# A change to a kernel

A Trainium2 kernel in raw Bass. Each change is traced through the code before it is run; then its result is given, and at the end why.

## The inputs

From the reference program:

~~~python
D_MODEL = 2048
BATCH = 1
SEQ = 512
DEPTH = 1
DEC_BATCH = 8
DEC_SEQ = 1
PAST_LEN = 1024
PAGE_SIZE = 128
MIX_WIDTH = D_MODEL
HEAD_DIM = 128
SB_HEADS = (MIX_WIDTH // 2) // HEAD_DIM
CM_DIM = 128
CM_HEADS = (MIX_WIDTH - SB_HEADS * HEAD_DIM) // CM_DIM
SB_W = SB_HEADS * HEAD_DIM
CM_W = CM_HEADS * CM_DIM
IN_W = 3 * SB_W + 2 * CM_W
CHUNK = 128
Q_BLOCK = 128
D_FF = ((8 * D_MODEL // 3 + 255) // 256) * 256
PLE_DIM = 256
EPS = 1e-6
SB_SCALE = 1.0 / math.sqrt(HEAD_DIM)
SB_BIAS_MIN = 2.0
SB_BIAS_MAX = 8.0
kernel_name = "hymba_stickbreak_chunkmlp_decode_step"
_drawn_inputs = setup_inputs
def setup_inputs(seed: int = 0) -> dict:
    key = jax.random.key(seed)
    ks = jax.random.split(key, 32)
    n_pages = PAST_LEN // PAGE_SIZE
    n_used = DEC_BATCH * n_pages
    n_phys = n_used + max(1, n_used // 4)
    def nrm(k, shape, s):
        return jax.random.normal(k, shape, jnp.float32) * s
    def gain(k, shape):
        return 1.0 + 0.1 * jax.random.normal(k, shape, jnp.float32)
    page_table = jax.random.permutation(ks[4], n_phys)[:n_used].reshape(DEC_BATCH, n_pages).astype(jnp.int32)
    sb_bias = (-jnp.linspace(SB_BIAS_MIN, SB_BIAS_MAX, SB_HEADS, dtype=jnp.float32)[None, :]
               + nrm(ks[25], (DEPTH, SB_HEADS), 0.1))
    return {
        "x_prompt": nrm(ks[0], (BATCH, SEQ, D_MODEL), 1.0),
        "x_sample": nrm(ks[1], (DEC_BATCH, DEC_SEQ, D_MODEL), 1.0),
        "cache_k": nrm(ks[2], (DEPTH, n_phys, PAGE_SIZE, SB_HEADS, HEAD_DIM), 1.0),
        "cache_v": nrm(ks[3], (DEPTH, n_phys, PAGE_SIZE, SB_HEADS, HEAD_DIM), 1.0),
        "page_table": page_table,
        "p_prompt": nrm(ks[5], (DEPTH, BATCH, SEQ, PLE_DIM), 1.0),
        "p_sample": nrm(ks[6], (DEPTH, DEC_BATCH, DEC_SEQ, PLE_DIM), 1.0),
        "g_mix": gain(ks[7], (DEPTH, D_MODEL)),
        "w_in": nrm(ks[8], (DEPTH, D_MODEL, IN_W), D_MODEL ** -0.5),
        "g_q": gain(ks[9], (DEPTH, HEAD_DIM)),
        "g_k": gain(ks[10], (DEPTH, HEAD_DIM)),
        "sb_bias": sb_bias,
        "sgu_ln_g": gain(ks[11], (DEPTH, CM_HEADS, CM_DIM)),
        "sgu_ln_b": nrm(ks[12], (DEPTH, CM_HEADS, CM_DIM), 0.02),
        "w_s": nrm(ks[13], (DEPTH, CM_HEADS, CHUNK, CHUNK), CHUNK ** -0.5),
        "b_s": gain(ks[14], (DEPTH, CM_HEADS, CHUNK)),
        "g_out_sb": gain(ks[15], (DEPTH, SB_W)),
        "g_out_cm": gain(ks[16], (DEPTH, CM_W)),
        "w_out": nrm(ks[17], (DEPTH, MIX_WIDTH, D_MODEL), MIX_WIDTH ** -0.5),
        "g_ffn": gain(ks[18], (DEPTH, D_MODEL)),
        "w_gate": nrm(ks[19], (DEPTH, D_MODEL, D_FF), D_MODEL ** -0.5),
        "w_up": nrm(ks[20], (DEPTH, D_MODEL, D_FF), D_MODEL ** -0.5),
        "w_down": nrm(ks[21], (DEPTH, D_FF, D_MODEL), D_FF ** -0.5),
        "g_ple": gain(ks[22], (DEPTH, D_MODEL)),
        "w_ple_gate": nrm(ks[23], (DEPTH, D_MODEL, D_MODEL), D_MODEL ** -0.5),
        "w_ple_proj": nrm(ks[24], (DEPTH, PLE_DIM, D_MODEL), PLE_DIM ** -0.5),
    }
def setup_inputs(seed=0):
    import zlib
    import numpy as np
    out = dict(_drawn_inputs(seed))
    spreads = {}
    factors = {'sgu_ln_b': 2.908, 'g_ple': 4.359}
    for name, (base, spread) in spreads.items():
        noise = np.random.default_rng([zlib.crc32(name.encode()), seed]).standard_normal(out[name].shape)
        drawn = base * np.exp(spread * noise) if base else spread * noise
        out[name] = __import__('jax').numpy.asarray(drawn.astype(out[name].dtype))
    for name, factor in factors.items():
        out[name] = (out[name] * factor).astype(out[name].dtype)
    return out
~~~

## The kernel

This version passes the check below. Parts that the changes do not touch are left out, as marked.

~~~python
from contextlib import ExitStack
import concourse.bass as bass
from concourse import mybir
F32 = mybir.dt.float32
F32R = mybir.dt.float32r
I32 = mybir.dt.int32
ALU = mybir.AluOpType
ACT = mybir.ActivationFunctionType
P = 128
D_MODEL = 2048
PROMPT = 512
SAMPLES = 8
TOK = PROMPT + SAMPLES
HALF = TOK // 2
HEADS = 8
PAGES = 8
# ... lines 17 to 20 left out
KT = D_MODEL // P
SLOTS = 16
FFN_GROUP = 4
FFN_CHUNKS = D_FF // P // FFN_GROUP
U_MLP = HEADS
# ... lines 26 to 29 left out
U_LOOP = U_FFN + 2 * FFN_GROUP
CHUNK_UNITS = 3 * FFN_GROUP
U_LAST_DOWN = U_LOOP + CHUNK_UNITS * (FFN_CHUNKS - 1)
U_PROJ = U_LAST_DOWN + FFN_GROUP
U_GATE = U_PROJ + 2
# ... lines 35 to 43 left out
def tiles_before(u):
# ... lines 45 to 53 left out
    if u <= U_PROJ:
        return T_LAST_DOWN + 4 * (u - U_LAST_DOWN)
# ... lines 56 to 62 stand in the diff
K_PER = 3
N_PAGES = SAMPLES * PAGES
# ... lines 65 to 68 left out
OFF = {0: 512, 1: 1024, 2: 896}
CELLS = 1280
def k_pages(period):
    if period < K_PERIOD:
        return range(0)
    first = K_PER * (period - K_PERIOD)
    return range(min(first, N_PAGES), min(first + K_PER, N_PAGES))
def build(nc, w_units, x_t, p_t, cache_k, cache_v, page_table, g_mix, g_out, g_ffn, g_ple, g_q, g_k,
          ln_g, ln_b, w_s_t, b_s, sb_bias, w_s00, y_t, k_t, v_t, chunk_v_t):
    q_rows_dram = nc.dram_tensor("q_rows_dram", (SAMPLES, HEADS * P), F32, kind="Internal").ap()
    with ExitStack() as ctx:
        def sb(name, shape, dt=F32, where=ctx):
            return where.enter_context(nc.sbuf_tensor(name, shape, dt))
        def sem(name):
            return ctx.enter_context(nc.semaphore(name))
        x_hi = sb("x_hi", [P, KT, TOK], F32R)
        x_lo = sb("x_lo", [P, KT, TOK], F32R)
# ... lines 86 to 98 stand in the diff
            soft_s = sb("soft_s", [P, PAGES * HEADS], where=early)
# ... lines 100 to 111 stand in the diff
        later = sb("later", [P, P])
# ... lines 113 to 115 left out
        one = sb("one", [P, 1])
        gain_mix = sb("gain_mix", [P, KT])
        gain_out = sb("gain_out", [P, KT])
        gain_ffn = sb("gain_ffn", [P, KT])
# ... lines 120 to 126 left out
        table = sb("table", [1, N_PAGES], I32)
        dot_pad = sb("dot_pad", [P, 1])
        a_s = sb("a_s", [P, 3, PAGES * HEADS])
        x_r = sb("x_r", [P, TOK])
        sq = sb("sq", [P, TOK])
# ... lines 132 to 146 left out
        h_sq = sb("h_sq", [P, 2, TOK])
        h_sum = sb("h_sum", [P, TOK])
# ... lines 149 to 153 left out
        mix_ps = ctx.enter_context(nc.psum_tensor("mix_ps", [P, 512], F32))
        def tile_ps(t):
            return out_ps[:, 2 * (t % 2):2 * (t % 2) + 2, 0:HALF]
        def halves(x):
# ... lines 158 to 169 stand in the diff
        p_in = sem("p_in")
# ... lines 171 to 174 left out
        hi_done = sem("hi_done")
        x_hi_done = sem("x_hi_done")
        sq_done = sem("sq_done")
        gelu_done = sem("gelu_done")
        ln_done = sem("ln_done")
        rstd_done = sem("rstd_done")
        root_done = sem("root_done")
# ... lines 182 to 188 left out
        lo_done = sem("lo_done")
        x_lo_done = sem("x_lo_done")
        sum_done = sem("sum_done")
        out_read = sem("out_read")
        norm_done = sem("norm_done")
# ... lines 194 to 197 left out
        r_done = sem("r_done")
        cm_done = sem("cm_done")
        k_used = sem("k_used")
# ... lines 201 to 208 left out
        act_done = sem("act_done")
# ... lines 210 to 215 stand in the diff
        sb_sum_done = sem("sb_sum_done")
        out_done = sem("out_done")
        x_sum_ready = sem("x_sum_ready")
        ms_ready = sem("ms_ready")
# ... lines 220 to 238 left out
        def reads_before(kind, u):
            return tok_jobs.index((kind, u))
        block = ctx.enter_context(nc.Block())
# ... lines 242 to 252 stand in the diff
                    if b:
                        sp.wait_ge(k_used, HEADS * j)
# ... lines 255 to 271 stand in the diff
                load_unit(u + 2)
                if u == K_PERIOD - 1:
# ... lines 274 to 280 stand in the diff
                    i = (u - U_KV - 2) // 2
                    sp.wait_ge(norm_done, 2 * HEADS + i + 1)
                    sp.dma_start(k_t[i], k_head[:, :]).then_inc(k_out, 16)
                    sp.wait_ge(out_read, U_KV + 2 * i + 2)
                    sp.dma_start(v_t[i], y[:, 1, :]).then_inc(v_out, 16)
                if u == U_KV + 2:
                    sp.wait_ge(cm_done, HEADS)
# ... lines 288 to 306 stand in the diff
                sp.wait_ge(h_final, KT + m + 1)
                sp.dma_start(y_t[:, m, :], h[:, m, :]).then_inc(y_out, 16)
            sp.wait_ge(y_out, 16 * KT)
            sp.wait_ge(k_out, 16 * HEADS)
            sp.wait_ge(v_out, 16 * HEADS)
            sp.wait_ge(chunk_out, 16)
        @block.gpsimd
        def _(pool):
            steps = [0]
            def chained(ins):
                steps[0] += 1
                ins.then_inc(pool_step, 1)
                pool.wait_ge(pool_step, steps[0])
# ... lines 320 to 326 left out
            chained(pool.affine_select(out=causal[:, :], in_=ones[:, :], compare_op=ALU.is_gt, fill=0.0,
# ... lines 328 to 348 stand in the diff
                        pool.wait_ge(q_rows_out, 16)
# ... lines 350 to 352 left out
                    pool.tensor_tensor(acc[:, :].rearrange("p (h d) -> p h d", h=HEADS), values, weights,
                                       ALU.mult).then_inc(v_used, 1)
# ... lines 355 to 364 stand in the diff
                if done is pool_step:
                    chained(ins)
                else:
                    ins.then_inc(done, 1)
                    pool.wait_ge(done, 1)
            jobs = [(LAST_K[j // PAGES] + 2 + j % PAGES * 0.25, "page", j) for j in range(N_PAGES)]
# ... lines 371 to 380 stand in the diff
                elif kind == "mlp":
# ... lines 382 to 387 left out
            for i in range(HEADS):
                add_squares(q[:, i, PROMPT:TOK], sb_r, slice(PROMPT, TOK),
# ... lines 390 to 396 stand in the diff
                             (bias[:, :], sb_bias.to_broadcast([P, HEADS])),
                             (w00[:, :], w_s00.to_broadcast([P, HEADS]))):
                act.dma_start(dst, src).then_inc(consts_in, 16)
            steps = [0]
            def chained(ins):
# ... lines 402 to 415 stand in the diff
                act.wait_ge(x_sum_ready, n + 1)
                act.activation(halves(dst), pair, ACT.Sqrt, bias=eps[:, 0:1], scale=1.0 / features)\
                    .then_inc(root_done, 1)
            def rstd(n):
                act.wait_ge(ms_ready, n + 1)
# ... lines 421 to 424 left out
            def square_head(n, src):
                if n:
                    act.wait_ge(norm_done, n)
                act.activation(sq[:, :], src, ACT.Square).then_inc(sq_done, 1)
            def soften(l, zz, done):
                chained(act.activation(l, zz, ACT.Abs))
                chained(act.activation(l, l, ACT.Exp, scale=-1.0))
                act.activation(l, l, ACT.Ln, bias=one[:, 0:1]).then_inc(done, 1)
            def square_residual(n, k):
# ... lines 434 to 458 stand in the diff
                    act.wait_ge(out_read, t + 1)
                    if i:
                        act.wait_ge(tok_read, reads_before("turn", U_MLP + 2 * i) + 1)
# ... lines 462 to 497 left out
                if u > U_OUT_SB:
                    for k in range(2 * (u - U_OUT_SB - 1), 2 * (u - U_OUT_SB)):
# ... lines 500 to 506 stand in the diff
                    root(2, HEADS * P, sb_r[:, :])
# ... lines 508 to 513 left out
                if u - 1 in SUM_END:
                    b = SUM_END.index(u - 1)
                    act.wait_ge(arg_s_done, b + 1)
                    if b >= 3:
                        act.wait_ge(v_used, PAGES * (b - 2))
                    act.activation(a_s[:, b % 3, :], z_s[:, :], ACT.Exp).then_inc(a_s_done, 1)
            act.wait_ge(out_done, T_FFN)
            for k in range(8, KT):
                if k >= KT - 2:
# ... lines 523 to 529 stand in the diff
                    root(3, D_MODEL, h_r[:, :])
                act.wait_ge(out_read, it * (2 * CHUNK_TILES) + (t + 1))
                act.activation(y_gate[:, :], y_gate[:, :], ACT.Silu).then_inc(silu_done, 1)
                split_w(u + 2, it, 16 * CHUNK_UNITS, 2 * CHUNK_TILES)
                act.wait_ge(act_done, it * (2 * FFN_GROUP) + (n + 1))
# ... lines 535 to 537 left out
            with act.Fori(0, (FFN_CHUNKS - 1) // 2) as it:
                for half in range(2):
                    u0 = U_LOOP + half * CHUNK_UNITS
# ... lines 541 to 545 left out
            for k in range(2):
                act.activation(x_hi[:, k, :], p_raw[:, k, :], ACT.Copy).then_inc(x_hi_done, 1)
            for g in range(FFN_GROUP):
                split_w(U_LAST_DOWN + g + 1)
                for k in range(4 * g, 4 * g + 4):
# ... lines 551 to 557 stand in the diff
            for k in range(2):
# ... lines 559 to 566 left out
        def _(dve):
            count = {}
            def chained(ins, done=vec_step):
                count[done.name] = count.get(done.name, 0) + 1
                ins.then_inc(done, 1)
                dve.wait_ge(done, count[done.name])
            def low_w(u, j, it=0):
                dve.wait_ge(hi_done, it * (4 * CHUNK_UNITS) + (2 * u + j + 1))
                cols = slice(j * 8 * P, (j + 1) * 8 * P)
                dve.tensor_tensor(w_lo[:, u % 2, cols], w_raw[:, u % 2, cols], w_hi[:, u % 2, cols],
                                  ALU.subtract).then_inc(lo_done, 1)
# ... lines 578 to 583 left out
            def add_square(n_sq, k, src, total):
                dve.wait_ge(sq_done, n_sq + k + 1)
                if k == 0:
                    chained(dve.tensor_copy(total, src), sum_done)
                else:
                    chained(dve.tensor_tensor(total, total, src, ALU.add), sum_done)
# ... lines 590 to 596 left out
            def take(t, dst, r):
                dve.wait_ge(out_done, t + 1)
                chained(dve.tensor_tensor(halves(dst), tile_ps(t), halves(r), ALU.mult), out_read)
            def score_page(j):
# ... lines 601 to 611 stand in the diff
                    dve.wait_ge(k_used, HEADS * (j + 1))
                    if b:
                        dve.wait_ge(a_s_done, b)
                    chained(dve.scalar_tensor_tensor(
                        out=z_s[:, :].rearrange("p (g h) -> p g h", h=HEADS),
                        in0=dot_s[:, :].rearrange("p (g h) -> p g h", h=HEADS), scalar=SCALE,
                        in1=bias[:, :].unsqueeze(1).to_broadcast([P, PAGES, HEADS]),
                        op0=ALU.mult, op1=ALU.add), z_s_done)
# ... lines 620 to 667 left out
            def take_turned(n):
                dve.wait_ge(turned, n + 1)
# ... lines 670 to 689 stand in the diff
                if u <= U_OUT:
                    if t > U_KV and t % 2 == 1 and t > U_KV + 2:
                        dve.wait_ge(v_out, 16 * ((t - U_KV - 1) // 2))
                    take(t, y[:, t % 2, :], x_r[:, :])
                else:
                    out_tile(2 * (u - U_OUT) - 1, cm_r if u <= U_OUT_SB else sb_r)
                if u - 1 in REDUCE_END:
                    b = REDUCE_END.index(u - 1)
                    dve.wait_ge(o_s_ready, b + 1)
                    if u - 1 in SUM_END:
                        dve.wait_ge(later_s_ready, SUM_END.index(u - 1) + 1)
                    chained(dve.tensor_copy(q[:, :, PROMPT + b], tok_ps[:, P:P + HEADS]), tok_read)
# ... lines 702 to 709 stand in the diff
                        dve.wait_ge(q_rows_ready, 1)
                        chained(dve.tensor_copy(acc[0:SAMPLES, :], pair_flat[0:SAMPLES, :]), pair_read)
                    else:
                        i = (u - U_MLP - 3) // 2
                        dve.wait_ge(mixed, i + 1)
                        chained(dve.tensor_tensor(
                            o_cm[:, i, 0:PROMPT].rearrange("p (c n) -> p c n", c=4),
                            mix_ps[:, :].rearrange("p (c n) -> p c n", c=4),
                            b_mix[:, i, :].unsqueeze(1).to_broadcast([P, 4, P]), ALU.add), mix_read)
                        dve.wait_ge(gelu_done, 2 * i + 2)
                        chained(dve.tensor_tensor(o_cm[:, i, :], o_cm[:, i, :], ug[:, :], ALU.mult), cm_done)
                    low_w(u + 1, 0)
                    low_w(u + 1, 1)
                    if u < U_KV:
                        i = (u - U_MLP - 1) // 2
                        dve.wait_ge(mean_ready, i + 1)
# ... lines 726 to 729 left out
                elif u <= U_KV:
# ... lines 731 to 733 left out
                    chained(dve.tensor_copy(chunk_v[:, i, :], vg[:, PROMPT:TOK]))
                    chained(dve.tensor_scalar(o_cm[:, i, PROMPT:TOK], vg[:, PROMPT:TOK], w00[:, i:i + 1],
                                              b_mix[:, i, 0:1], ALU.mult, ALU.add))
                    low_w(u + 1, 0)
                    low_w(u + 1, 1)
                    take_turned(i)
                elif u <= U_OUT and u % 2 == 0:
                    i = (u - U_KV - 2) // 2
                    if u == U_OUT:
                        for k in range(HEADS):
                            low_x(HEADS + k, o_cm[:, k, :], gain_out[:, HEADS + k:HEADS + k + 1])
                    logits(i)
                    low_w(u + 1, 0)
                    low_w(u + 1, 1)
                    keep_head(i)
                    take_turned(HEADS + i)
                else:
                    if u > U_OUT + 1:
                        low_w(u + 1, 0)
                        low_w(u + 1, 1)
                if U_KV < u <= U_OUT + 1 and u % 2 == 1:
                    i = (u - U_KV - 1) // 2
                    if i:
                        exponents(i - 1)
                        mask_weights(i - 1)
                    if u > U_KV + 1:
                        low_w(u + 1, 0)
                        low_w(u + 1, 1)
# ... lines 762 to 769 left out
                if u == SB_ROOT:
                    invert(2, sb_r[:, :])
                    for k in range(HEADS):
                        low_x(k, q[:, k, :], gain_out[:, k:k + 1])
                if u in SUM_END:
                    keep_sample(SUM_END.index(u))
                for j in k_pages(u):
                    score_page(j)
                if u > U_OUT_SB:
# ... lines 779 to 792 stand in the diff
            def gate_up(u, n, t, par, g, it=0):
# ... lines 794 to 833 left out
            for g in range(FFN_GROUP):
                for j in range(4):
                    k = 4 * g + j
                    if j < 2:
                        low_w(U_LAST_DOWN + g + 1, j)
# ... lines 839 to 845 stand in the diff
# ... lines 846 to 860 left out
        def _(pe):
            def block_products(u, blk, t, hi, lo, first, last):
                cols = slice(blk * P, (blk + 1) * P)
                terms = ((w_hi, hi), (w_hi, lo), (w_lo, hi))
                for n, (w, x) in enumerate(terms):
                    for a in range(2):
                        mm = pe.matmul(out_ps[:, 2 * (t % 2) + a, 0:HALF], w[:, u % 2, cols],
                                       x[:, a * HALF:(a + 1) * HALF],
# ... lines 869 to 879 stand in the diff
                    if b % per == 0 and t >= 2:
                        pe.wait_ge(out_read, it * (2 * CHUNK_TILES) + (t - 1))
                    if each:
                        each(b)
                    hi, lo = operand(b)
                    block_products(u, b, t, hi, lo, b % per == 0, b % per == per - 1)
# ... lines 886 to 891 left out
            def sum_features(n, x, ready, done, reader):
                pe.wait_ge(ready, done)
                wait_free(pair_free, reader)
                for a in range(2):
                    mm = pe.matmul(pair_ps[:, a, 0:HALF], ones[:, :], x[:, a * HALF:(a + 1) * HALF],
                                   start=True, stop=True)
                return mm
            def turn(n, src, u):
                pe.wait_ge(tok_read, reads_before("turn", u))
                for c in range(4):
# ... lines 902 to 907 stand in the diff
# ... lines 908 to 959 left out
            def sum_later_sample(b, u):
# ... lines 961 to 965 left out
                pe.matmul(tok_ps[:, 0:n], ones[:, :], soft_s[:, 0:n], start=False, stop=True,
# ... lines 967 to 980 stand in the diff
                    elif u <= U_KV:
# ... lines 982 to 984 left out
                    elif u <= U_OUT + 1 and u % 2 == 1:
# ... lines 986 to 992 stand in the diff
# ... lines 993 to 995 left out
# ... lines 996 to 1009 stand in the diff
                        mm = pe.transpose(pair_flat[0:SAMPLES, hd * P:(hd + 1) * P], q[:, hd, PROMPT:TOK],
                                          ident[:, :])
# ... lines 1012 to 1018 stand in the diff
# ... lines 1019 to 1025 left out
                if u == SB_ROOT - 1:
                    sum_features(2, sb_r, sb_sum_done, 1, (root_done, 3)).then_inc(x_sum_ready, 1)
# ... lines 1028 to 1044 stand in the diff
            pe.wait_ge(act_lo_done, FFN_GROUP * FFN_CHUNKS)
            for g in range(FFN_GROUP):
# ... lines 1047 to 1056 stand in the diff
           g_ple, w_ple_gate, w_ple_proj):
# ... lines 1058 to 1123 left out
~~~

## The check

Each version is built for the chip and then run in the instruction-level simulator with its race detector on. The run must end, and the outputs must be finite and agree with the reference within bounds. A version can fail by a data race, a semaphore race, a deadlock, NaN or inf, wrong values, a read of memory that it has not written, or a refusal by the build. The simulator fills memory that was never written with NaN and refuses most reads of bytes that still belong to an earlier tile.

## Change 1, to the kernel above

~~~diff
--- before.py
+++ after.py
@@ -56,7 +56,12 @@
     if u <= U_GATE:
         return T_PROJ + 8 * (u - U_PROJ)
     return T_GATE + u - U_GATE
-CONSTS = 12
+X_PIECES = [0, 2, 4, 8, 12, 16]
+POOL_SQUARES = 4
+X_SQUARES = KT - POOL_SQUARES
+POOL_LO = 3
+CONSTS = 11
+RING = 4
 CM_ROOT = U_OUT - 2
 SB_ROOT = U_OUT + 4
 K_PERIOD = 10
@@ -86,13 +91,12 @@
         w_raw = sb("w_raw", [P, 2, SLOTS * P])
         w_hi = sb("w_hi", [P, 2, SLOTS * P], F32R)
         w_lo = sb("w_lo", [P, 2, SLOTS * P], F32R)
+        H_ROWS, H_SCRATCH = 7, 11
         with ExitStack() as early:
-            k_ring = sb("k_ring", [P, 2, HEADS * P], where=early)
+            sb("first_tiles", [P, H_ROWS, TOK], where=early)
             q_rows = sb("q_rows", [P, HEADS * P], where=early)
+            acc = sb("acc", [P, HEADS * P], where=early)
             dot_s = sb("dot_s", [P, PAGES * HEADS], where=early)
-            acc = sb("acc", [P, HEADS * P], where=early)
-            v_ring = sb("v_ring", [P, 2, HEADS * P], where=early)
-            sb("pad", [P, 32], where=early)
             keep = sb("keep", [P, CELLS], where=early)
             pool_sq = sb("pool_sq", [P, TOK], where=early)
             z_s = sb("z_s", [P, PAGES * HEADS], where=early)
@@ -100,12 +104,16 @@
             keep_s = sb("keep_s", [P, PAGES * HEADS], where=early)
             chunk_v = sb("chunk_v", [P, HEADS, SAMPLES], where=early)
         h = sb("h", [P, KT, TOK])
-        H_KEYS, H_PAGES = 6, 12
         with ExitStack() as early:
             q = sb("q", [P, HEADS, TOK], where=early)
             o_cm = sb("o_cm", [P, HEADS, TOK], where=early)
         with ExitStack() as late:
             proj = sb("proj", [P, KT, TOK], where=late)
+        with ExitStack() as early:
+            x_sq = sb("x_sq", [P, KT, TOK], where=early)
+        with ExitStack() as early:
+            k_ring = sb("k_ring", [P, RING, HEADS * P], where=early)
+            v_ring = sb("v_ring", [P, RING, HEADS * P], where=early)
         act_hi = sb("act_hi", [P, 2, FFN_GROUP, TOK], F32R)
         act_lo = sb("act_lo", [P, 2, FFN_GROUP, TOK], F32R)
         ones = sb("ones", [P, P])
@@ -158,12 +166,14 @@
             return x.rearrange("p (a n) -> p a n", a=2)
         pair = pair_ps[:, :, 0:HALF]
         pair_flat = pair_ps[:, :, :].rearrange("p a n -> p (a n)")
-        x_in = [sem(f"x_in{i}") for i in range(4)]
+        x_in = [sem(f"x_in{i}") for i in range(len(X_PIECES) - 1)]
         w_in = [sem(f"w_in{i}") for i in range(2)]
+        w_in_first = sem("w_in_first")
+        gain_in = sem("gain_in")
         consts_in = sem("consts_in")
         table_in = sem("table_in")
-        k_in = [sem(f"k_in{i}") for i in range(2)]
-        v_in = [sem(f"v_in{i}") for i in range(2)]
+        k_in = [sem(f"k_in{i}") for i in range(RING)]
+        v_in = [sem(f"v_in{i}") for i in range(RING)]
         q_rows_out = sem("q_rows_out")
         q_rows_in = sem("q_rows_in")
         h_in = [sem(f"h_in{i}") for i in range(3)]
@@ -210,6 +220,8 @@
         act_lo_done = sem("act_lo_done")
         h_final = sem("h_final")
         built = sem("built")
+        pool_lo_done = sem("pool_lo_done")
+        pool_sum_done = sem("pool_sum_done")
         pool_step = sem("pool_step")
         v_used = sem("v_used")
         cm_sum_done = sem("cm_sum_done")
@@ -242,11 +254,15 @@
         @block.sync
         def _(sp):
             def load_unit(u):
-                if u >= 2:
-                    sp.wait_ge(lo_done, 2 * u - 2)
+                if u in (2, 3):
+                    sp.wait_ge(lo_done, 1)
+                    sp.wait_ge(pool_lo_done, (1, 3)[u - 2])
+                elif u > 3:
+                    sp.wait_ge(lo_done, 2 * u - 2 - POOL_LO)
                 sp.dma_start(w_raw[:, u % 2, :], w_units[u]).then_inc(w_in[u % 2], 16)
             def load_x(i):
-                sp.dma_start(h[:, 4 * i:4 * i + 4, :], x_t[:, 4 * i:4 * i + 4, :]).then_inc(x_in[i], 16)
+                tiles = slice(X_PIECES[i], X_PIECES[i + 1])
+                sp.dma_start(h[:, tiles, :], x_t[:, tiles, :]).then_inc(x_in[i], 16)
             def load_k(j):
                 b, pg = divmod(j, PAGES)
                 if pg == 0:
@@ -255,17 +271,20 @@
                     sp.dma_start(q_rows[:, :], q_rows_dram[b:b + 1, :].to_broadcast([P, HEADS * P]))\
                         .then_inc(q_rows_in, 16)
                 page = sp.value_load(table[0:1, j:j + 1], min_val=0, max_val=N_PHYS - 1)
-                if j >= 2:
-                    sp.wait_ge(k_used, HEADS * (j - 1))
-                sp.dma_start(k_ring[:, j % 2, :],
+                if j >= RING:
+                    sp.wait_ge(k_used, HEADS * (j - RING + 1))
+                sp.dma_start(k_ring[:, j % RING, :],
                              cache_k[bass.ds(page, 1), :, :].rearrange("a p n -> (a p) n"))\
-                    .then_inc(k_in[j % 2], 16)
-            sp.dma_start(table[:, :], page_table).then_inc(table_in, 16)
+                    .then_inc(k_in[j % RING], 16)
             load_x(0)
-            load_unit(0)
-            for i in range(1, 4):
+            half = SLOTS * P // 2
+            sp.dma_start(w_raw[:, 0, 0:half], w_units[0, :, 0:half]).then_inc(w_in_first, 16)
+            load_x(1)
+            sp.dma_start(w_raw[:, 0, half:], w_units[0, :, half:]).then_inc(w_in[0], 16)
+            for i in range(2, len(X_PIECES) - 1):
                 load_x(i)
             load_unit(1)
+            sp.dma_start(table[:, :], page_table).then_inc(table_in, 16)
             sp.wait_ge(table_in, 16)
             next_k = 0
             for u in range(U_FFN):
@@ -274,7 +293,7 @@
                     sp.wait_ge(pair_read, 1)
                     sp.dma_start(q_rows_dram, acc[0:SAMPLES, :]).then_inc(q_rows_out, 16)
                     sp.wait_ge(q_rows_out, 16)
-                while u >= K_PERIOD - 1 and next_k < min(N_PAGES, K_PER * (u + 1 - K_PERIOD) + 2):
+                while u >= K_PERIOD - 1 and next_k < min(N_PAGES, K_PER * (u + 1 - K_PERIOD) + RING):
                     load_k(next_k)
                     next_k += 1
                 if U_KV + 2 <= u <= U_OUT and u % 2 == 0:
@@ -288,19 +307,19 @@
                     sp.dma_start(chunk_v_t, chunk_v[:, :, :]).then_inc(chunk_out, 16)
                 if u == LAST_K[-1] + 3:
                     sp.wait_ge(z_s_done, SAMPLES)
-                    sp.dma_start(h[:, 0:H_KEYS, :], x_t[:, 0:H_KEYS, :]).then_inc(h_in[0], 16)
+                    sp.dma_start(h[:, 0:H_ROWS, :], x_t[:, 0:H_ROWS, :]).then_inc(h_in[0], 16)
                 if u == REDUCE_END[-1] + 2:
                     sp.wait_ge(tok_read, reads_before("reduce", REDUCE_END[-1]) + 1)
-                    sp.dma_start(h[:, H_KEYS:H_PAGES, :], x_t[:, H_KEYS:H_PAGES, :]).then_inc(h_in[1], 16)
+                    sp.dma_start(h[:, H_ROWS:H_SCRATCH, :], x_t[:, H_ROWS:H_SCRATCH, :]).then_inc(h_in[1], 16)
                 if u == U_OUT + 3:
                     sp.wait_ge(av_ready, HEADS)
                     sp.wait_ge(sb_sum_done, 1)
-                    sp.dma_start(h[:, H_PAGES:KT, :], x_t[:, H_PAGES:KT, :]).then_inc(h_in[2], 16)
+                    sp.dma_start(h[:, H_SCRATCH:KT, :], x_t[:, H_SCRATCH:KT, :]).then_inc(h_in[2], 16)
                 if u == U_OUT_SB:
                     sp.dma_start(p_raw[:, :, :], p_t).then_inc(p_in, 16)
             with sp.Fori((U_FFN + 2) // 2, UNITS // 2) as i:
                 for s in range(2):
-                    sp.wait_ge(lo_done, 4 * i + (2 * s - 2))
+                    sp.wait_ge(lo_done, 4 * i + (2 * s - 2 - POOL_LO))
                     sp.dma_start(w_raw[:, s, :], w_units[bass.ds(2 * i + s, 1), :, :]
                                  .rearrange("a p n -> (a p) n")).then_inc(w_in[s], 16)
             for m in range(KT):
@@ -328,21 +347,45 @@
                                        base=0, pattern=[[1, P]], channel_multiplier=-1))
             chained(pool.affine_select(out=ident[:, :], in_=ones[:, :], compare_op=ALU.is_equal,
                                        fill=0.0, base=0, pattern=[[-1, P]], channel_multiplier=1))
+            pool.memset(one[:, :], 1.0).then_inc(built, 1)
+            def low_w(u, j):
+                pool.wait_ge(hi_done, 2 * u + j + 1)
+                cols = slice(j * 8 * P, (j + 1) * 8 * P)
+                pool.tensor_tensor(w_lo[:, u, cols], w_raw[:, u, cols], w_hi[:, u, cols], ALU.subtract)\
+                    .then_inc(pool_lo_done, 1)
+            def square_input(k):
+                ins = pool.tensor_tensor(x_sq[:, k, :], h[:, k, :], h[:, k, :], ALU.mult)
+                chained(ins)
+                if k:
+                    ins = pool.tensor_tensor(x_sq[:, 0, :], x_sq[:, 0, :], x_sq[:, k, :], ALU.add)
+                    if k == POOL_SQUARES - 1:
+                        ins.then_inc(pool_sum_done, 1)
+                    else:
+                        chained(ins)
+            pool.wait_ge(x_in[0], 16)
+            square_input(0)
+            low_w(0, 1)
+            pool.wait_ge(x_in[1], 16)
+            square_input(1)
+            square_input(2)
+            low_w(1, 0)
+            low_w(1, 1)
+            square_input(3)
             pool.wait_ge(consts_in, CONSTS * 16)
             pool.affine_select(out=w_mix[:, :, :], in_=w_mix[:, :, :], compare_op=ALU.is_ge, fill=0.0,
                                base=0, pattern=[[0, HEADS], [1, P]], channel_multiplier=-1)\
                 .then_inc(built, 1)
             def load_v(j):
                 page = pool.value_load(table[0:1, j:j + 1], min_val=0, max_val=N_PHYS - 1)
-                if j >= 2:
-                    pool.wait_ge(v_used, j - 1)
-                pool.dma_start(v_ring[:, j % 2, :],
+                if j >= RING:
+                    pool.wait_ge(v_used, j - RING + 1)
+                pool.dma_start(v_ring[:, j % RING, :],
                                cache_v[bass.ds(page, 1), :, :].rearrange("a p n -> (a p) n"))\
-                    .then_inc(v_in[j % 2], 16)
+                    .then_inc(v_in[j % RING], 16)
             def add_page(j):
                 b, pg = divmod(j, PAGES)
-                pool.wait_ge(v_in[j % 2], 16 * (j // 2 + 1))
-                values = v_ring[:, j % 2, :].rearrange("p (h d) -> p h d", h=HEADS)
+                pool.wait_ge(v_in[j % RING], 16 * (j // RING + 1))
+                values = v_ring[:, j % RING, :].rearrange("p (h d) -> p h d", h=HEADS)
                 weights = a_s[:, b % 3, pg * HEADS:(pg + 1) * HEADS].unsqueeze(2).to_broadcast([P, HEADS, P])
                 if pg == 0:
                     if b == 0:
@@ -355,10 +398,10 @@
                 else:
                     chained(pool.tensor_tensor(values, values, weights, ALU.mult))
                     pool.wait_ge(v_used, j)
-                    pool.tensor_tensor(acc[:, :], acc[:, :], v_ring[:, j % 2, :], ALU.add)\
+                    pool.tensor_tensor(acc[:, :], acc[:, :], v_ring[:, j % RING, :], ALU.add)\
                         .then_inc(v_used, 1)
-                if j + 2 < N_PAGES:
-                    load_v(j + 2)
+                if j + RING < N_PAGES:
+                    load_v(j + RING)
             def add_squares(x, total, cols, done=pool_step):
                 chained(pool.tensor_tensor(pool_sq[:, cols], x, x, ALU.mult))
                 ins = pool.tensor_tensor(total[:, cols], total[:, cols], pool_sq[:, cols], ALU.add)
@@ -371,10 +414,9 @@
             jobs += [(U_MLP + 3.5 + 2 * i, "mlp", i) for i in range(HEADS)]
             jobs += [(U_KV + 3.7 + 2 * i, "attention", i) for i in range(HEADS)]
             pool.wait_ge(table_in, 16)
-            pool.wait_ge(x_lo_done, KT)
-            pool.wait_ge(sq_done, KT)
-            load_v(0)
-            load_v(1)
+            pool.wait_ge(r_done, 1)
+            for j in range(RING):
+                load_v(j)
             for _, kind, i in sorted(jobs):
                 if kind == "page":
                     add_page(i)
@@ -390,7 +432,8 @@
                             sb_sum_done if i == HEADS - 1 else pool_step)
         @block.scalar
         def _(act):
-            for dst, src in ((gain_mix[:, :], g_mix), (gain_out[:, :], g_out), (gain_ffn[:, :], g_ffn),
+            act.dma_start(gain_mix[:, :], g_mix).then_inc(gain_in, 16)
+            for dst, src in ((gain_out[:, :], g_out), (gain_ffn[:, :], g_ffn),
                              (gain_ple[:, :], g_ple), (gain_q[:, :], g_q), (gain_k[:, :], g_k),
                              (lng[:, :], ln_g), (lnb[:, :], ln_b), (w_mix[:, :, :], w_s_t),
                              (b_mix[:, :, :], b_s.to_broadcast([P, HEADS, P])),
@@ -402,14 +445,15 @@
                 steps[0] += 1
                 ins.then_inc(act_step, 1)
                 act.wait_ge(act_step, steps[0])
+            def high_w(u, j):
+                cols = slice(j * 8 * P, (j + 1) * 8 * P)
+                act.activation(w_hi[:, u % 2, cols], w_raw[:, u % 2, cols], ACT.Copy).then_inc(hi_done, 1)
             def split_w(u, it=0, landed=0, tiles=0):
                 act.wait_ge(w_in[u % 2], it * landed + 16 * (u // 2 + 1))
                 if u >= 2:
                     act.wait_ge(out_done, it * tiles + tiles_before(u - 1))
                 for j in range(2):
-                    cols = slice(j * 8 * P, (j + 1) * 8 * P)
-                    act.activation(w_hi[:, u % 2, cols], w_raw[:, u % 2, cols], ACT.Copy)\
-                        .then_inc(hi_done, 1)
+                    high_w(u, j)
             def split(dst, src, gain):
                 act.activation(dst, src, ACT.Copy, scale=gain).then_inc(x_hi_done, 1)
             def root(n, features, dst):
@@ -434,25 +478,32 @@
                 if k >= 2:
                     act.wait_ge(sum_done, n + k - 1)
                 act.activation(h_sq[:, k % 2, :], h[:, k, :], ACT.Square).then_inc(sq_done, 1)
-            act.wait_ge(consts_in, CONSTS * 16)
-            act.wait_ge(built, 1)
+            act.wait_ge(gain_in, 16)
             for k in range(KT):
-                if k % 4 == 0:
-                    act.wait_ge(x_in[k // 4], 16)
+                if k in X_PIECES:
+                    act.wait_ge(x_in[X_PIECES.index(k)], 16)
                 split(x_hi[:, k, :], h[:, k, :], gain_mix[:, k:k + 1])
+                if k == 1:
+                    act.wait_ge(w_in_first, 16)
+                    high_w(0, 0)
                 if k == 3:
-                    split_w(0)
-                if k >= 2:
-                    act.wait_ge(sum_done, k - 1)
-                act.activation(y[:, k % 2, :], h[:, k, :], ACT.Square).then_inc(sq_done, 1)
+                    act.wait_ge(w_in[0], 16)
+                    high_w(0, 1)
             split_w(1)
+            for k in range(POOL_SQUARES, KT):
+                act.activation(x_sq[:, k, :], h[:, k, :], ACT.Square).then_inc(sq_done, 1)
+            split_w(2)
+            act.wait_ge(built, 2)
             root(0, D_MODEL, x_r[:, :])
             for u in range(1, U_FFN):
                 t = u - 1
                 if u <= U_MLP:
+                    if u == 2:
+                        split_w(u + 1)
                     act.wait_ge(out_read, t + 1)
                     square_head(t, y[:, t % 2, :])
-                    split_w(u + 1)
+                    if u > 2:
+                        split_w(u + 1)
                     rstd(t)
                 elif u <= U_KV and u % 2 == 1:
                     i = (u - U_MLP - 1) // 2
@@ -500,7 +551,7 @@
                         act.wait_ge(h_final, k + 1)
                         if k < 8:
                             split(x_hi[:, 8 + k, :], h[:, k, :], gain_ffn[:, k:k + 1])
-                        square_residual(KT, k)
+                        square_residual(1, k)
                 if u == CM_ROOT:
                     root(1, HEADS * P, cm_r[:, :])
                 if u == SB_ROOT:
@@ -523,7 +574,7 @@
                     act.wait_ge(h_final, k + 1)
                 split(x_hi[:, k - 8, :], h[:, k, :], gain_ffn[:, k:k + 1])
             for k in range(KT - 2, KT):
-                square_residual(KT, k)
+                square_residual(1, k)
             def gate_up(u, n, t, par, g, it=0):
                 split_w(u + 1, it, 16 * CHUNK_UNITS, 2 * CHUNK_TILES)
                 if u == U_FFN:
@@ -551,7 +602,7 @@
                     act.wait_ge(out_read, T_LAST_DOWN + k + 1)
                     if k >= 2:
                         split(x_hi[:, k, :], h[:, k, :], gain_ple[:, k:k + 1])
-                    square_residual(2 * KT, k)
+                    square_residual(1 + KT, k)
             split_w(U_PROJ + 1)
             split_w(U_GATE)
             act.wait_ge(out_done, T_GATE)
@@ -601,11 +652,11 @@
                 b, pg = divmod(j, PAGES)
                 if pg == 0:
                     dve.wait_ge(q_rows_in, 16 * (b + 1))
-                dve.wait_ge(k_in[j % 2], 16 * (j // 2 + 1))
+                dve.wait_ge(k_in[j % RING], 16 * (j // RING + 1))
                 for hd in range(HEADS):
                     cols = slice(hd * P, (hd + 1) * P)
                     at = pg * HEADS + hd
-                    dve.tensor_tensor_reduce(k_ring[:, j % 2, cols], k_ring[:, j % 2, cols],
+                    dve.tensor_tensor_reduce(k_ring[:, j % RING, cols], k_ring[:, j % RING, cols],
                                              q_rows[:, cols], 1.0, 0.0, ALU.mult, ALU.add,
                                              dot_s[:, at:at + 1]).then_inc(k_used, 1)
                 if pg == PAGES - 1:
@@ -670,20 +721,28 @@
                 chained(dve.tensor_copy(v_tok[:, :, :].rearrange("p c n -> p (c n)"), tok_ps[:, :]), tok_read)
             def out_tile(n, r):
                 m = n % KT
-                if n in (0, H_KEYS, H_PAGES):
-                    dve.wait_ge(h_in[(0, H_KEYS, H_PAGES).index(n)], 16)
+                if n in (0, H_ROWS, H_SCRATCH):
+                    dve.wait_ge(h_in[(0, H_ROWS, H_SCRATCH).index(n)], 16)
                 take(T_OUT + n, sq[:, :], r[:, :])
                 chained(dve.tensor_tensor(h[:, m, :], h[:, m, :], sq[:, :], ALU.add),
                         h_final if n >= KT else vec_step)
-            dve.wait_ge(built, 1)
+            dve.wait_ge(gain_in, 16)
             for k in range(KT):
                 low_x(k, h[:, k, :], gain_mix[:, k:k + 1])
-                if k == 3:
+                if k == 1:
                     low_w(0, 0)
-                    low_w(0, 1)
-                add_square(0, k, y[:, k % 2, :], x_r[:, :])
-            low_w(1, 0)
-            low_w(1, 1)
+            dve.wait_ge(sq_done, X_SQUARES)
+            first, half = POOL_SQUARES, X_SQUARES // 2
+            while half:
+                chained(dve.tensor_tensor(x_sq[:, first:first + half, :], x_sq[:, first:first + half, :],
+                                          x_sq[:, first + half:first + 2 * half, :], ALU.add))
+                half = half // 2
+            chained(dve.tensor_tensor(x_r[:, :], x_sq[:, first, :], x_sq[:, first + 2, :], ALU.add))
+            dve.wait_ge(pool_sum_done, 1)
+            chained(dve.tensor_tensor(x_r[:, :], x_r[:, :], x_sq[:, 0, :], ALU.add), sum_done)
+            low_w(2, 0)
+            low_w(2, 1)
+            dve.wait_ge(built, 2)
             invert(0, x_r[:, :])
             for u in range(1, U_FFN):
                 t = u - 1
@@ -702,8 +761,9 @@
                 if u - 1 in SUM_END:
                     weigh_sample(SUM_END.index(u - 1))
                 if u <= U_MLP:
-                    low_w(u + 1, 0)
-                    low_w(u + 1, 1)
+                    if u > 1:
+                        low_w(u + 1, 0)
+                        low_w(u + 1, 1)
                     normalise(t, q[:, t, :], y[:, t % 2, :], gain_q[:, 0:1])
                 elif u <= U_KV + 1 and u % 2 == 1:
                     if u == U_MLP + 1:
@@ -779,14 +839,14 @@
                     for k in range(2 * (u - U_OUT_SB - 1), 2 * (u - U_OUT_SB)):
                         if k < 8:
                             low_x(8 + k, h[:, k, :], gain_ffn[:, k:k + 1])
-                        add_square(KT + 3 * HEADS, k, h_sq[:, k % 2, :], h_sum[:, :])
+                        add_square(X_SQUARES + 3 * HEADS, k, h_sq[:, k % 2, :], h_sum[:, :])
                 if u >= U_OUT:
                     out_tile(2 * (u - U_OUT), cm_r if u < U_OUT_SB else sb_r)
             out_tile(2 * KT - 1, sb_r)
             for k in range(8, KT):
                 low_x(k - 8, h[:, k, :], gain_ffn[:, k:k + 1])
             for k in range(KT - 2, KT):
-                add_square(KT + 3 * HEADS, k, h_sq[:, k % 2, :], h_sum[:, :])
+                add_square(X_SQUARES + 3 * HEADS, k, h_sq[:, k % 2, :], h_sum[:, :])
             def take_loop(t, dst, it):
                 dve.wait_ge(out_done, it * (2 * CHUNK_TILES) + (t + 1))
                 dve.tensor_tensor(halves(dst), tile_ps(t), halves(h_r[:, :]), ALU.mult).then_inc(out_read, 1)
@@ -839,7 +899,7 @@
                     down_tile(T_LAST_DOWN + k, k)
                     if k >= 2:
                         low_x(k, h[:, k, :], gain_ple[:, k:k + 1])
-                    add_square(2 * KT + 3 * HEADS, k, h_sq[:, k % 2, :], h_sum[:, :])
+                    add_square(X_SQUARES + 3 * HEADS + KT, k, h_sq[:, k % 2, :], h_sum[:, :])
             for m in range(KT):
                 if m % 8 < 2:
                     low_w(U_PROJ + 1 + m // 8, m % 8)
@@ -869,11 +929,14 @@
                                        start=first and n == 0, stop=last and n == len(terms) - 1)
                 if last:
                     mm.then_inc(out_done, 1)
-            def unit(u, blocks, tiles, operand, each=None, it=0, between=None):
+            def unit(u, tiles, operand, each=None, it=0, between=None):
                 per = SLOTS // tiles
                 for b in range(SLOTS):
-                    if b % 8 == 0:
-                        pe.wait_ge(lo_done, it * (4 * CHUNK_UNITS) + (2 * u + b // 8 + 1))
+                    if b % 8 == 0 and 0 < 2 * u + b // 8 <= POOL_LO:
+                        pe.wait_ge(pool_lo_done, 2 * u + b // 8)
+                    elif b % 8 == 0:
+                        past = POOL_LO if u else 0
+                        pe.wait_ge(lo_done, it * (4 * CHUNK_UNITS) + (2 * u + b // 8 + 1 - past))
                     if b == 8 and between:
                         between()
                     t = tiles_before(u) + b // per
@@ -902,6 +965,7 @@
                     mm = pe.transpose(tok_ps[:, c * P:(c + 1) * P], src[:, c * P:(c + 1) * P], ident[:, :])
                 mm.then_inc(turned, 1)
             def mix(i):
+                pe.wait_ge(built, 2)
                 pe.wait_ge(tok_read, reads_before("turn", U_MLP + 2 + 2 * i) + 1)
                 wait_free(mix_free, (mix_read, i + 1))
                 for c in range(4):
@@ -967,14 +1031,15 @@
                           skip_group_check=True).then_inc(later_s_ready, 1)
             def in_operand(b):
                 return x_hi[:, b, :], x_lo[:, b, :]
+            unit(0, 1, in_operand, each=lambda b: pe.wait_ge(x_lo_done, b + 1))
             pe.wait_ge(built, 1)
-            unit(0, None, 1, in_operand, each=lambda b: pe.wait_ge(x_lo_done, b + 1))
-            sum_features(0, x_r, sum_done, KT, (root_done, 1)).then_inc(x_sum_ready, 1)
             for u in range(1, U_FFN):
                 def between():
-                    if u <= U_MLP:
-                        n = u - 1
-                        sum_features(n, sq, sq_done, KT + n + 1, (ln_done, n + 1)).then_inc(ms_ready, 1)
+                    if u == 1:
+                        sum_features(0, x_r, sum_done, 1, (root_done, 1)).then_inc(x_sum_ready, 1)
+                    elif u <= U_MLP:
+                        n = u - 1 if u > 2 else 0
+                        sum_features(n, sq, sq_done, X_SQUARES + n + 1, (ln_done, n + 1)).then_inc(ms_ready, 1)
                     elif u < U_KV and u % 2 == 1:
                         i = (u - U_MLP - 1) // 2
                         sum_features(i, vg, gelu_done, 2 * i + 1, (centred, i + 1)).then_inc(mean_ready, 1)
@@ -986,7 +1051,7 @@
                         i = (u - U_KV - 1) // 2
                         if u < U_OUT:
                             n = 2 * HEADS + i
-                            sum_features(n, sq, sq_done, KT + n + 1, (ln_done, n + 1)).then_inc(ms_ready, 1)
+                            sum_features(n, sq, sq_done, X_SQUARES + n + 1, (ln_done, n + 1)).then_inc(ms_ready, 1)
                         if i:
                             attend(i - 1, u)
                     elif u <= U_OUT:
@@ -996,14 +1061,16 @@
                         if u == CM_ROOT:
                             sum_features(1, cm_r, cm_sum_done, 1, (root_done, 2)).then_inc(x_sum_ready, 1)
                 if u < U_OUT:
-                    unit(u, None, 1, in_operand, between=between)
+                    unit(u, 1, in_operand, between=between)
                 else:
                     slot0 = HEADS if u < U_OUT_SB else 0
                     n0 = KT if u < U_OUT_SB else KT + HEADS
-                    unit(u, None, 2, lambda b: in_operand(slot0 + b % 8), between=between,
+                    unit(u, 2, lambda b: in_operand(slot0 + b % 8), between=between,
                          each=(lambda b: pe.wait_ge(x_lo_done, n0 + b % 8 + 1))
                          if u in (U_OUT, U_OUT_SB) else None)
-                if u == U_MLP:
+                if u == 2:
+                    sum_features(1, sq, sq_done, X_SQUARES + 2, (ln_done, 2)).then_inc(ms_ready, 1)
+                elif u == U_MLP:
                     pe.wait_ge(norm_done, HEADS)
                     wait_free(pair_free, (pair_read, 1))
                     for hd in range(HEADS):
@@ -1012,7 +1079,7 @@
                     mm.then_inc(q_rows_ready, 1)
                 elif U_MLP < u < U_KV and u % 2 == 1:
                     n = HEADS + (u - U_MLP - 1) // 2
-                    sum_features(n, sq, sq_done, KT + n + 1, (ln_done, n + 1)).then_inc(ms_ready, 1)
+                    sum_features(n, sq, sq_done, X_SQUARES + n + 1, (ln_done, n + 1)).then_inc(ms_ready, 1)
                 elif U_MLP < u <= U_KV:
                     mix((u - U_MLP - 2) // 2)
                 elif U_KV < u < U_OUT and u % 2 == 1:
@@ -1028,17 +1095,17 @@
             def ffn_operand(b):
                 return in_operand((b + 8) % KT)
             for u in range(U_FFN, U_LOOP):
-                unit(u, None, 1, ffn_operand,
+                unit(u, 1, ffn_operand,
                      each=(lambda b: pe.wait_ge(x_lo_done, 2 * KT + b + 1)) if u == U_FFN else None)
                 if u == U_FFN:
-                    sum_features(3, h_sum, sum_done, 2 * KT, (root_done, 4)).then_inc(x_sum_ready, 1)
+                    sum_features(3, h_sum, sum_done, 1 + KT, (root_done, 4)).then_inc(x_sum_ready, 1)
             def down_unit(u, par, it=0):
-                unit(u, None, 4, lambda b: (act_hi[:, par, b % 4, :], act_lo[:, par, b % 4, :]), it=it)
+                unit(u, 4, lambda b: (act_hi[:, par, b % 4, :], act_lo[:, par, b % 4, :]), it=it)
             with pe.Fori(0, (FFN_CHUNKS - 1) // 2) as it:
                 for half in range(2):
                     u0 = U_LOOP + half * CHUNK_UNITS
                     for x in range(2 * FFN_GROUP):
-                        unit(u0 + x, None, 1, ffn_operand, it=it)
+                        unit(u0 + x, 1, ffn_operand, it=it)
                     pe.wait_ge(act_lo_done, it * (2 * FFN_GROUP) + FFN_GROUP * (1 + half))
                     for g in range(FFN_GROUP):
                         down_unit(u0 + 2 * FFN_GROUP + g, half, it)
@@ -1047,10 +1114,10 @@
                 down_unit(U_LAST_DOWN + g, (FFN_CHUNKS - 1) % 2)
             pe.wait_ge(x_lo_done, 3 * KT + 2)
             for s in range(2):
-                unit(U_PROJ + s, None, 8, lambda b: in_operand(b % 2))
-            sum_features(4, h_sum, sum_done, 3 * KT, (root_done, 5)).then_inc(x_sum_ready, 1)
+                unit(U_PROJ + s, 8, lambda b: in_operand(b % 2))
+            sum_features(4, h_sum, sum_done, 1 + 2 * KT, (root_done, 5)).then_inc(x_sum_ready, 1)
             for m in range(KT):
-                unit(U_GATE + m, None, 1, lambda b: in_operand((b + 2) % KT),
+                unit(U_GATE + m, 1, lambda b: in_operand((b + 2) % KT),
                      each=(lambda b: pe.wait_ge(x_lo_done, 3 * KT + 2 + b + 1)) if m == 0 else None)
 def kernel(x_prompt, x_sample, cache_k, cache_v, page_table, p_prompt, p_sample, g_mix, w_in, g_q, g_k,
            sb_bias, sgu_ln_g, sgu_ln_b, w_s, b_s, g_out_sb, g_out_cm, w_out, g_ffn, w_gate, w_up, w_down,
~~~

### Trace

1. Hunks in order.
 - Constants: `X_PIECES`, `POOL_SQUARES = 4`, `X_SQUARES` = 12, `POOL_LO = 3`, `CONSTS` 12 to 11, `RING = 4`.
 - Early buffers under `h`: the rings leave, `first_tiles` enters, `acc` moves, and the boundaries become 7 and 11.
 - New blocks after `proj`: `x_sq`; then `k_ring` and `v_ring` with four slots each.
 - Semaphores: five `x_in`, `w_in_first`, `gain_in`, four `k_in` and `v_in`, `pool_lo_done`, `pool_sum_done`.
 - Sync: weight waits, split load of unit 0, ring depth, table moved, h reload ranges.
 - Pool: three `low_w` halves, squares of tiles 0 to 3, ring depth, start condition `r_done`.
 - Scalar: `high_w`, reordered prologue, twelve squares, `split_w(2)` early.
 - Vector: tree sum over `x_sq`, `low_w(2, ...)` early, offsets of `sq_done`.
 - PE: `unit` loses an argument, waits on `pool_lo_done`, moved sums, new counts.

2. Constants. One `dma_start` moves from `consts_in` to `gain_in`, so 12 becomes 11. The users of `gain_mix` wait `gain_in` 16. This closes.

3. Early layout under `h`, in words per partition: `first_tiles` 0..3640, `q_rows` ..4664, `acc` ..5688, `dot_s` ..5752, `keep` ..7032, `pool_sq` ..7552, three 64-word tiles ..7744, `chunk_v` ..7808. Row 7 starts at 3640, row 11 at 5720. The second reload covers `q_rows`, `acc` and half of `dot_s`, after `tok_read` of the last reduce. `dot_s` was last read before `z_s_done` reached 8, which was waited at the first reload. Rows 0..6 hold only the input. These boundaries fit.

4. The new blocks beside `proj`. Which addresses do they get? Each `with ExitStack()` block is flat and closes before the next opens, so its space is returned. The `h` region shows what the code relies on: `early` closes and `h` takes the same base, which is why rows are reloaded in pieces. The next base, B, is handled the same way: `q` takes B..B+4160 and `o_cm` B+4160..B+8320. Then that block closes, `proj` takes B..B+8320 and closes, `x_sq` takes B..B+8320 and closes, `k_ring` takes B..B+4096 and `v_ring` B+4096..B+8192, and finally `act_hi` and `act_lo` (4160 each) take B..B+8320 for good.
 Could the allocator have put `q` elsewhere? x_hi, x_lo, three weight buffers, h and the B region already make 16640 + 12288 + 8320 + 8320 = 45568 words. A further disjoint 8320 gives 53888 words, above the roughly 208 KiB (53248 words) that the Trainium skill's SBUF page gives as usable. The overlap is therefore real, and the rings lie on `q` and `o_cm`.

5. Is `x_sq` safe on top of `q`? Its last reader is the vector chain ending in `sum_done`. `q` is first written by `normalise(0, ...)` on the vector engine later. The pool part of `x_sq` is covered by `pool_sum_done`. This alias is ordered.

6. Is `v_ring` safe? The pool runs `pool.wait_ge(r_done, 1)` and then `load_v(0)` to `load_v(3)`. These DMAs write B+4096..B+8192: that is `q[:, 7, 456:520]`, then all of `o_cm` but the last 128 words. They signal only `v_in[0..3]`, and the printed waiter on those is `add_page(j)` on the pool. At u = 8 the vector engine runs `normalise(7, q[:, 7, :], ...)`, writing `q[:, 7, :]`. Its waits concern `out_done`, `rstd` and low weights; no printed wait involves `v_in`. The DMA of page 0 and that write touch words B+4096..B+4160 with nothing ordering them. Even a late write leaves the page corrupted before `add_page(0)` reads it, since `jobs` places page 0 after the first K pages.

7. The `o_cm` part. At u = 11 the vector engine writes `o_cm[:, 0, 0:PROMPT]`, and at u = 10 `o_cm[:, 0, PROMPT:TOK]`. V pages 0 to 3 occupy those bytes and are not all consumed then. Later, `load_v(j + RING)` waits only `v_used`, so a fresh page overwrites finished `o_cm` heads, which `low_x(HEADS + k, o_cm[:, k, :], ...)` still reads at U_OUT.

8. `k_ring`. `load_k(0)` runs at u = 9, after `pair_read`, so the eight q-row transposes are past. The page still lands on B..B+1024, which is `q[:, 0, :]` and most of `q[:, 1, :]`. `logits(i)` belongs to the attention units after U_KV and uses prompt queries; its PE lines are left out, but `low_x(k, q[:, k, :], ...)` at SB_ROOT and the printed write `q[:, :, PROMPT + b]` show that `q` remains live. `tensor_tensor_reduce` also writes products in place over these bytes. Nothing lets the next page's DMA wait for the later `q` users, such as the reads at SB_ROOT: `k_used` counts only score operations. The write of `q[:, :, PROMPT + b]` after a reduce falls into k slots that may be in flight.

9. Weight counters. `lo_done` order on vector: (0,0), (2,0), (2,1), ... Pool: (0,1), (1,0), (1,1). Load of unit 2 waits `lo_done` 1 and pool 1; unit 3 waits pool 3; unit 4 waits 8 - 2 - 3 = 3. PE at unit 2 block 0 waits 4 + 1 - 3 = 2, at unit 0 block 0 waits 1. The loop form gives the same 2u - 5. Correct.

10. Input sum. `half` = 6: tiles 4..9 add 10..15; 3: tiles 4..6 add 7..9; 1: tile 4 adds 5; then 4 + 6. Pool adds 0..3. All sixteen are included. `sum_done` is 1, and later counts 1 + KT and 1 + 2·KT follow.

11. Start-up progress. PE unit 0 needs x_lo 16 and the pool half (0,1), which needs `hi_done` 2, reached at k = 3 on scalar. `split_w(2)` needs `out_done` 1 and unit 2's DMA, both reachable. Sum 0 sits between blocks of unit 1; head 0 sits in unit 2, head 1 after it, with `split_w(3)` issued first on scalar. No cycle appears. Pieces of x: tiles 0-1 under `x_in[0]`, 2-3 under `x_in[1]`; `k in X_PIECES` covers 0, 2, 4, 8, 12. Fine. Unit 0's first weight half has its own semaphore, so its partial counts do not mix.

12. Weighing. The counters and the prologue hold together. The rings do not: the V loads start at once after `r_done` on bytes that the vector engine writes as `q` head 7 and `o_cm`, with no wait between them. That happens on every schedule, before wrong values can reach an output, and the detector would see unordered accesses to the same SBUF. The forecast is a data race; wrong values would be the fallback if it went unreported.

Verdict before the run: it fails with a data race (chance of passing: 5 in 100).

### Result

The version failed with a data race.

~~~text
RaceCondition: Single-core race (core 0)
WRITE(q) without proper synchronization with prior op WRITE(v_ring) that updates v_in0 to 16, but this WRITE only waited on v_in0 >= 0. The prior op is SDMA packets on SWDGE queue 0 (qPoolDynamic) engines 0,1,2,3,4,5,6,7,8,9,10,11,12,13,14,15 (#0 on engine 0).
Prior Instruction I-1314 :  PL DMACopy out=[dt.float32@v_ring_set:[[4096, 128], [1, 1024]], R64[Pool_bcreg0_lo:Pool_bcreg0_hi]] in=[dt.float32@cache_v_set:R[Pool_tmp_1312][[1024, 128], [1, 1024]], R64[Pool_bcreg0_lo:Pool_bcreg0_hi]] queue=qPoolDynamic mode=Copy oob_is_err=True cce_op=AluOpType.bypass single_packet=False ant_dge_precooked=False  update:S[v_in0]+=16
Current Instruction I-3986 : DVE TensorScalarPtr wait:S[rstd_done]>=8 out=[dt.float32@q_set+3640:[[4160, 128], [1, 520]]] in=[dt.float32@y_set+520:[[1040, 128], [1, 520]], dt.float32@gain_q_set:[[1, 128], [1, 1]], dt.float32@sq_set:[[520, 128], [1, 520]]] op0=AluOpType.mult reverse0=False op1=AluOpType.mult reverse1=False apply_transpose=False is_tensor_scalar_addr=False is_scalar_tensor_tensor=True is_tensor_tensor_scan=False negate_second_output=False  update:S[norm_done]++1
~~~

## Trying a fix

Step 6 found it: v_ring's DMA (I-1314, v_in0 to 16) and normalise's write at q_set+3640 (I-3986, rstd_done>=8) share words without a v_in0 wait. Both rings must leave q and o_cm; under h, 8320 - 4168 words admit four slots altogether, so RING must be 2.

~~~diff
--- before.py
+++ after.py
@@ -62,5 +62,5 @@
 POOL_LO = 3
 CONSTS = 11
-RING = 4
+RING = 2
 CM_ROOT = U_OUT - 2
 SB_ROOT = U_OUT + 4
@@ -92,10 +92,12 @@
         w_hi = sb("w_hi", [P, 2, SLOTS * P], F32R)
         w_lo = sb("w_lo", [P, 2, SLOTS * P], F32R)
-        H_ROWS, H_SCRATCH = 7, 11
+        H_ROWS, H_SCRATCH = 6, 12
         with ExitStack() as early:
-            sb("first_tiles", [P, H_ROWS, TOK], where=early)
+            k_ring = sb("k_ring", [P, RING, HEADS * P], where=early)
             q_rows = sb("q_rows", [P, HEADS * P], where=early)
+            dot_s = sb("dot_s", [P, PAGES * HEADS], where=early)
             acc = sb("acc", [P, HEADS * P], where=early)
-            dot_s = sb("dot_s", [P, PAGES * HEADS], where=early)
+            v_ring = sb("v_ring", [P, RING, HEADS * P], where=early)
+            sb("pad", [P, 32], where=early)
             keep = sb("keep", [P, CELLS], where=early)
             pool_sq = sb("pool_sq", [P, TOK], where=early)
@@ -112,7 +114,4 @@
         with ExitStack() as early:
             x_sq = sb("x_sq", [P, KT, TOK], where=early)
-        with ExitStack() as early:
-            k_ring = sb("k_ring", [P, RING, HEADS * P], where=early)
-            v_ring = sb("v_ring", [P, RING, HEADS * P], where=early)
         act_hi = sb("act_hi", [P, 2, FFN_GROUP, TOK], F32R)
         act_lo = sb("act_lo", [P, 2, FFN_GROUP, TOK], F32R)
@@ -415,4 +414,5 @@
             jobs += [(U_KV + 3.7 + 2 * i, "attention", i) for i in range(HEADS)]
             pool.wait_ge(table_in, 16)
+            pool.wait_ge(x_lo_done, KT)
             pool.wait_ge(r_done, 1)
             for j in range(RING):
~~~

The rings return under h, where rows 6 and 12 start at words 3120 and 6240, so each reload keeps the wait that frees its bytes. Ring depth and prefetch counts match the passing kernel. V loads wait for x_lo_done KT and r_done, after every input read of h. The tile block ends at 8296 of 8320 words. What remains is a second fault in the new prologue, its Pool weight halves or the x_sq overlap; its printed counts close. Chance of passing: 84 in 100.

The patched version passed the check.

The pass confirms the repair: both rings are back under `h`, clear of `q` and `o_cm`, so the fault is cured in the simulator, though the patched version was not run on a chip. It gives up the four-slot rings, the deeper prefetch and the `first_tiles` layout; the Pool squares, weight halves and tree sum stay. No run tested the added `x_lo_done` wait alone, so its need is not proven. That `x_lo_done` and `r_done` follow the input's readers of `h` rests on left-out lines of `low_x` and `invert`.

## Why change 1 failed

A flat `ExitStack` block gives its space to the next, so buffers of successive blocks can share addresses. Where they do, each use of one must be ordered before the next write of the other to the shared bytes. Values that are needed at the same time must not share bytes at all. Before change 1 the rings lay under `h`: the Pool waited `x_lo_done` and `sq_done` for the input's readers, and the reloads waited for the rings' readers.

A chip would be harmed. The Trainium skill's DMA page makes the completion semaphore the ordering for landed data, and by the code both values are needed: page 0 until `add_page(0)`, `q` head 7 at least until the printed `pe.transpose` of `q[:, hd, PROMPT:TOK]` after unit U_MLP. Whichever write lands last destroys 64 words of the other.

The trace in hindsight. The forecast was right. Steps 4 and 6 decided it, and the message names the pair that step 6 found.

Two details are false. Step 7 puts V pages 0 to 3 on the bytes of `o_cm[:, 0, :]`; those are words 4160 to 4680, which lie in slot 0 (4096 to 5120), so only page 0 of the four is there, and pages 1 to 3 lie on later words of `o_cm`. Step 8 puts the whole write of `q[:, :, PROMPT + b]` in K slots; head 7's word, 4152 + b, is in V slot 0. Neither changes the verdict.

The further overlaps in steps 7 and 8, V pages on `o_cm` and K pages on `q`, follow from the same layout, but the failing run stopped before reporting them. The patched version has neither. Its pass also supports steps 5 and 9 to 11, whose `x_sq` placement and counters it keeps. Step 8 partly rested on left-out attention lines, and step 11 on the left-out lines of `tiles_before`.

To carry over. When a change moves a buffer into another block that closes and reuses a base, compute its word range against each buffer of that base. For every pair that shares words, find, at each change from one to the other, what orders the last use of one before the next write of the other, DMAs issued ahead included. Where both values are needed at once, no wait helps and the buffers need separate words.
